# A change to a kernel

A Trainium2 kernel in raw Bass. Each change is traced through the code before it is run; then its result is given, and at the end why.

## The inputs

From the reference program:

~~~python
D_MODEL = 1024
BATCH = 1
SEQ = 256
DEPTH = 1
EPS = 1e-6
CONV_WIDTH = 4
N_BRANCHES = 3
GMLP_WIDTH = D_MODEL
GMLP_GROUPS = 8
GMLP_GROUP_DIM = GMLP_WIDTH // GMLP_GROUPS
GMLP_CHUNK = 128
LRU_WIDTH = D_MODEL
LRU_HEADS = 8
LRU_HEAD_DIM = LRU_WIDTH // LRU_HEADS
LRU_C = 8.0
SSD_WIDTH = D_MODEL
SSD_HEAD_DIM = 64
SSD_HEADS = SSD_WIDTH // SSD_HEAD_DIM
SSD_GROUPS = 4
SSD_HEADS_PER_GROUP = SSD_HEADS // SSD_GROUPS
SSD_STATE = 128
SSD_CHUNK = 128
SSD_CONV_DIM = SSD_WIDTH + 2 * SSD_GROUPS * SSD_STATE
MLP_HIDDEN = 4 * D_MODEL
GMLP_IN = 2 * GMLP_WIDTH
LRU_IN = 2 * LRU_WIDTH
SSD_IN = SSD_WIDTH + SSD_CONV_DIM + SSD_HEADS
GATE_IN = N_BRANCHES * D_MODEL
D_IN = GMLP_IN + LRU_IN + SSD_IN + GATE_IN
SPLIT_POINTS = (GMLP_IN,
                GMLP_IN + LRU_IN,
                GMLP_IN + LRU_IN + SSD_WIDTH,
                GMLP_IN + LRU_IN + SSD_WIDTH + SSD_CONV_DIM,
                GMLP_IN + LRU_IN + SSD_IN)
HEAD_DIM = 64
ATT_HEADS = 8
D_FF = 2816
def setup_inputs(seed=0):
    out = dict(first_inputs(seed))
    for name, value in second_inputs(seed + 1).items():
        if name != "x":
            out[name + "_2"] = value
    return out
def setup_inputs(seed=0):
    import zlib
    import numpy as np
    out = dict(_drawn_inputs(seed))
    spreads = {}
    factors = {'lru_b_r': 8.0,
     'lru_b_i': 6.653,
     'rwkv_w2_2': 2.798,
     'rwkv_k_k_2': 2.768,
     'rwkv_lnx_w_2': 3.679,
     'rwkv_lnx_b_2': 22.2,
     'ffn2_post_g_2': 3.543,
     'attn_out_g_2': 2.824,
     'rwkv_r_k_2': 2.892}
    for name, (base, spread) in spreads.items():
        noise = np.random.default_rng([zlib.crc32(name.encode()), seed]).standard_normal(out[name].shape)
        drawn = base * np.exp(spread * noise) if base else spread * noise
        out[name] = __import__('jax').numpy.asarray(drawn.astype(out[name].dtype))
    for name, factor in factors.items():
        out[name] = (out[name] * factor).astype(out[name].dtype)
    return out
~~~

## The kernel

This version passes the check below. Parts that the changes do not touch are left out, as marked.

~~~python
from contextlib import ExitStack
import numpy as np
import concourse.bass as bass
from concourse import mybir
F32 = mybir.dt.float32
F32R = mybir.dt.float32r
BF16 = mybir.dt.bfloat16
ALU = mybir.AluOpType
ACT = mybir.ActivationFunctionType
AX_X = mybir.AxisListType.X
P = 128
T = 256
D = 1024
KB = D // P
CH = 128
NCH = T // CH
RING = 4
WRING = 6
# ... lines 19 to 21 left out
SSD_HEADS = 16
# ... lines 23 to 25 left out
HD = 64
AB = 4
RC = 64
# ... lines 29 to 49 left out
        self.name, self.dram, self.first, self.n = name, dram, first, n
        self.start, self.slot, self.operand, self.kt, self.lead = start, slot, operand, kt, lead
# ... lines 52 to 54 left out
        self.tile, self.slot = {}, {}
# ... lines 56 to 61 left out
class Plan:
    def __init__(self):
        self.segs, self.mixed, self.tiles, self.rings, self.before = {}, {}, [], [], []
        self.last, self.turn = {}, 0
# ... lines 66 to 69 left out
        self.last[ring] = len(self.rings)
        self.rings.append(ring)
    def product(self, led=None):
# ... lines 73 to 78 left out
        self.last, self.turn = {}, 1
    def seg(self, name, dram, first, n, operand, kt=KB, lead=0, by_token=False, order=None):
        self.segs[name] = Segment(name, dram, first, n, len(self.tiles), len(self.rings), operand, kt, lead)
# ... lines 82 to 150 left out
    def do(self, ins):
        ins.then_inc(self.sem, 1)
        self.n += 1
    def settle(self, back=0):
        self.eng.wait_ge(self.sem, self.n - back)
SMALL_EVENTS = (
    "x_in x_half consts_in late_in lru_w_in step_v step_a sq rms_mm rms_sqrt hi_ready lo_ready tiles_used evacuated "
    "act_out op_ready zeroed taps ssd_silu conv_done dt_mm dt_scaled sp_z sp_act dt_made "
    "xs_tr xs_ev b_tr b_ev cb_mm cbm xdec st_mm st_ev rb_mm e_exp ex_exp mt ce y_mm y_ev "
    "yz gn_sq gn_mm gn_sqrt gn_done "
    "v_stat_mm v_cent v_sq v_sqrt v_scaled v_norm v_tr v_ev gws mix_mm "
    "lru_conv ri_mm ri_sig gated_in lru_at lru_q lru_sqrt "
    "hid_t hid_hi acc_done tok_ev tok_sq tok_sd turned op_hi inv_h inv_wide mean_h h_root gains_in x_gained "
    "rope_in att_in masks_in padded us_in lora_in lora_mm lora_sig g_ev kk_norm kd_in "
    "l_ex decay_exp r_scaled wt_made bonus_in bonus_mm rope_swap rope_ev "
    "vt_tr vt_ev s_mm s_ev s_red s_exp p_tr p_ev o_mm o_ev o_sq o_sqrt o_fin o_tr "
    "v_tok_mm v_tok_ev kka cb_made cbaq_made y_att_ev prod_mm nt_ev nt_in qb_ev ac_ev qc_ev ct_ev bt_ev "
    "tt_first u_mm u_ev t_ev tt_mm tt_ev bonus_ev y_taken "
    "x_mm x_ev sa_mm sa_ev yy_mm ss_mm ss_ev y_sq y_sqrt y_norm y_fm y_inner"
).split()
def allocate(nc, ctx):
# ... lines 172 to 183 left out
    k.tri = sb("tri", [P, P])
    k.blk = sb("block_ones", [P, P])
    k.rs = sb("rs", [P, T])
# ... lines 187 to 193 left out
    k.pre = sb("pre", [P, RING, T])
    k.small = sb("small", [P, 640])
    arena_floats = 22592
    arena_at = -(-nc.sbuf_base // 32) * 32
    k.arena = sb("arena", [P, arena_floats + 6 * KB * T])
    k.operand = {}
    for n, name in enumerate(("A", "B0", "B1")):
        off = arena_at + 4 * (arena_floats + 2 * n * KB * T)
        k.operand[name] = [
            nc.alloc_sbuf_tensor_at(f"operand_{name}_{part}", [P, KB, T], F32R, offset=off + 4 * h * KB * T)
            for h, part in enumerate(("hi", "lo"))]
# ... lines 205 to 211 stand in the diff
    k.turn_bank = [k.bank[2], k.slots[1]]
    k.landed = [ctx.enter_context(nc.semaphore(f"landed{i}")) for i in range(WRING)]
    k.s = {name: ctx.enter_context(nc.semaphore(name)) for name in SMALL_EVENTS}
    k.plan = plan()
    k.segs, k.mixed = k.plan.segs, k.plan.mixed
    k.total = len(k.plan.tiles)
    k.widths = [w for _, _, w in k.plan.tiles]
    k.product = [(k.slots if where == "slot" else k.bank)[i] for where, i in k.plan.rings]
    k.before = k.plan.before
    k.made, n = {}, 0
    for name, blocks, buf in OPERANDS:
# ... lines 223 to 235 left out
    for name, blocks in ACT_SEGMENTS:
        k.act_before[name], n = n, n + blocks
        k.act_after[name] = n
    def region(start, blocks, width=T):
        return k.arena[:, start:start + blocks * width].rearrange("p (b t) -> p b t", b=blocks)
    pad = T + 3
    k.xbc_pad = region(0, 16, pad)
    k.xdt = region(0, NCH, D)
    k.xdec = k.arena[:, 2048:3072]
    k.state = k.arena[:, 3072:4096]
    k.gm_sq = region(0, 8)
    k.xc = region(4144, 16)
# ... lines 248 to 254 stand in the diff
    k.mt = by_pair(16432, T)
    k.ex = by_pair(16432 + 1024, P)
# ... lines 257 to 259 left out
    k.vt = region(4144, NCH, D)
    k.m = region(18480, 8)
    k.cbm = region(18480, NCH * GROUPS, P)
    k.bt = k.arena[:, 18480 + 1024:18480 + 1536]
# ... lines 264 to 269 left out
    k.xb = k.z
# ... lines 271 to 284 left out
    k.qkv = region(7712, 12)
    k.gout = region(3072, 4)
    tail = arena_floats
    k.lw = region(tail + 4096, 8)
    k.bonus = region(tail + 6144, 4)
    k.kk_sq = region(tail + 7168, 4)
    k.kk_wide = region(tail + 7168, 8, P)
# ... lines 292 to 299 stand in the diff
    k.en = region(17952, 8)
    k.kd = region(20000, 8)
    k.cbaq = k.arena[:, tail + 4096:tail + 12288].rearrange("p (w d b t) -> p w d b t", w=4, d=2, b=AB)
    k.att_v = region(tail, NCH, 512)
    k.att_s = region(tail + 1024, 2, 512)
    k.att_p = region(tail + 2048, 2, 512)
    k.att_o = region(tail + 3072, NCH, 512)
# ... lines 307 to 315 left out
    k.xs, k.sa, k.st = units(0), units(512), units(2048)
# ... lines 317 to 335 left out
        self.sp = s[:, 328:368]
        self.ea = s[:, 368:384]
        self.adt = s[:, 384:416]
# ... lines 339 to 362 left out
def sync_program(k, sp, a, out):
    qkv = k.segs["qkv"]
    sp.dma_start(k.x[:, 0:4, :], a["x"][:, 0:4, :]).then_inc(k.s["x_in"], 16)
    for t, (dram, index, w) in enumerate(k.plan.tiles):
        slot = t % WRING
        if t == 1:
            sp.dma_start(k.x[:, 4:8, :], a["x"][:, 4:8, :]).then_inc(k.s["x_half"], 16)
        for what in range(2):
            if t == qkv.start + 4 * what + 10:
# ... lines 372 to 378 stand in the diff
            sp.wait_ge(k.s["tiles_used"], t - WRING + 1)
        sp.dma_start(k.raw[:, slot, 0:w], a[dram][index, :, 0:w]).then_inc(k.landed[slot], 16)
    for i, (m, half) in enumerate(BY_TOKENS):
        cols = slice(512 * half, 512 * half + 512)
        sp.wait_ge(k.s["tok_ev"], 4 * FFN2_P + i + 1)
        sp.dma_start(out[:, m, cols], k.x_tok[:, m, cols]).then_inc(k.s["x_in"], 16)
    sp.wait_ge(k.s["x_in"], 96)
def gpsimd_program(k, pool):
    def low_parts(first, last):
        for t in range(first, last):
            slot, w = t % WRING, k.widths[t]
            pool.wait_ge(k.s["hi_ready"], t + 1)
            for part in (slice(0, w // 2), slice(w // 2, w)):
# ... lines 392 to 394 left out
    before_rwkv = k.segs["out_2"].start
    pool.wait_ge(k.s["lo_ready"], 1)
    low_parts(1, before_rwkv)
# ... lines 398 to 406 stand in the diff
    mm, w_hi, w_lo = k.nc.tensor.matmul, k.whi[:, slot, n], k.wlo[:, slot, n]
    mm(ps, w_hi, op.hi[:, b, :], start=b == 0, stop=False)
    mm(ps, w_hi, op.lo[:, b, :], start=False, stop=False)
    return mm(ps, w_lo, op.hi[:, b, :], start=False, stop=b == blocks - 1)
# ... lines 411 to 418 left out
def tile_product(k, pe, t, n, op, kt, first=False):
    pe.wait_ge(k.s["lo_ready"], t + 1)
    if k.before[n] is not None:
        pe.wait_ge(k.s["evacuated"], k.before[n] + 1)
# ... lines 423 to 425 left out
        last = block_product(k, k.product[n][:, 0:T], t % WRING, op, b, kt)
    last.then_inc(k.s["tiles_used"], 1)
def dense(k, pe, name, after=None):
    seg = k.segs[name]
    op = k.made[seg.operand]
    if seg.lead:
        leading(k, pe, seg.start, seg.slot, op, seg.kt)
    for i in range(seg.lead, seg.n):
        tile_product(k, pe, seg.start + i, seg.slot + i, op, seg.kt, first=i == 0)
        if after:
            after(i)
# ... lines 437 to 442 left out
def token_product(k, pe, t, op, j, n, order, ready=None):
    mm, slot, b = k.nc.tensor.matmul, t % WRING, j % KB
# ... lines 445 to 449 left out
    for m, half in order:
# ... lines 451 to 455 left out
        last = mm(ps, hi, k.wlo[:, slot, cols], start=False, stop=j == n - 1)
# ... lines 457 to 460 left out
def turn(k, pe, p, src, slots_used):
    pe.wait_ge(k.s["evacuated"], slots_used)
    for half in range(2):
# ... lines 464 to 470 left out
def turn_stream(k, pe, p, slots_used, natural=False):
    pe.wait_ge(k.s["evacuated"], slots_used)
    for m, first, last in ((0, 0, KB), (1, 0, KB // 2), (1, KB // 2, KB)):
# ... lines 474 to 479 left out
def column_sums(k, src, blocks, bank, weights=None):
    for b in range(blocks):
        last = k.nc.tensor.matmul(bank, (weights or k.ones)[:], src[:, b, :], start=b == 0, stop=b == blocks - 1)
    return last
def tensor_program(k, pe):
    s, mm, c = k.s, k.nc.tensor.matmul, Small(k)
# ... lines 486 to 489 left out
        last = mm(k.bank[0][:, 0:T], k.ones[:], src[:, b, :], start=b == 0, stop=b == KB - 1)
        if b == KB - 1:
            last.then_inc(s["rms_mm"], 1)
    def sums_behind_first(name, src):
        norm = norms[0]
        norms[0] += 1
        def after(i):
# ... lines 497 to 499 left out
        dense(k, pe, name, after=after)
# ... lines 501 to 508 left out
        last = mm(ps, k.wdt_lo[:, b, :], op.hi[:, b, :], start=False, stop=b == KB - 1)
# ... lines 510 to 519 left out
        ch, half = n // 2, n % 2
# ... lines 521 to 526 left out
    def cb(ch):
        if ch == 0:
            pe.wait_ge(s["xs_ev"], 4)
        else:
            pe.wait_ge(s["b_ev"], 1)
# ... lines 532 to 535 left out
        last.then_inc(s["cb_mm"], 1)
    def states(half):
# ... lines 538 to 541 left out
        last.then_inc(s["st_mm"], 1)
    def ssd_inputs(i):
        if i == 1:
            pe.wait_ge(s["dt_made"], 2)
            mm(k.bank[1][:, 0:32], k.tri[:], c.adt, start=True, stop=True)
            mm(k.bank[1][:, 32:64], k.ones[:], c.adt, start=True, stop=True).then_inc(s["dt_mm"], 1)
# ... lines 548 to 554 left out
        elif i == 5:
            pe.wait_ge(s["xs_ev"], 3)
            for g in range(GROUPS):
                last = k.nc.tensor.transpose(k.bank[2][:, g * P:(g + 1) * P], k.xc[:, 8 + g, 0:P], k.ident[:])
            last.then_inc(s["b_tr"], 1)
# ... lines 560 to 590 stand in the diff
            h, q = 2 * n + i, 64 * i
            mm(y[q:q + 64, 0:P], k.xdt[:, 0, h * 64:h * 64 + 64], k.mt[:, n % 2, i, 0:P], start=True, stop=True)
            mm(y[q:q + 64, P:T], k.xdt[:, 1, h * 64:h * 64 + 64], k.mt[:, n % 2, i, P:T], start=True, stop=False)
            if i == 0:
# ... lines 595 to 601 stand in the diff
    pe.wait_ge(s["act_out"], k.act_after["v"])
    pe.wait_ge(s["y_ev"], 8)
    column_sums(k, k.v, KB, k.bank[2][:, 0:T]).then_inc(s["v_stat_mm"], 1)
    dense(k, pe, "gt")
# ... lines 606 to 609 left out
        ch, half = n // 2, n % 2
# ... lines 611 to 642 left out
    def recurrent_gates(b):
# ... lines 644 to 649 left out
        mm(k.bank[2 + b % 2][:, T:512], k.wi[:, b, :], k.xb[:, b, :], start=True, stop=True).then_inc(s["ri_mm"], 1)
# ... lines 651 to 655 left out
        for two in (order[0:2], order[2:4]):
# ... lines 657 to 671 left out
    def mixed(name, order, scale_behind=None):
# ... lines 673 to 675 left out
        first = m.order[0]
        leading(k, pe, m.tile[first], m.slot[first], op, KB)
        for kind, j in m.order[LEAD:]:
            t, slot = m.tile[kind, j], m.slot[kind, j]
            if kind == "down":
                if j == 0:
                    pe.wait_ge(s["evacuated"], m.slot[first] + LEAD)
# ... lines 683 to 709 left out
    def behind_rwkv(i):
        if i == LEAD:
            stream_scale(True)
        if i == 6:
            pe.wait_ge(s["rope_in"], 48)
            pe.wait_ge(s["lora_in"], 1)
            pe.wait_ge(s["evacuated"], k.segs["rwkv_in"].slot + LEAD)
            lora(0, k.us[:, 12, :], 0, both_rows).then_inc(s["lora_mm"], 1)
        if i == 9:
            pe.wait_ge(s["lora_sig"], 8)
            pe.wait_ge(s["evacuated"], k.segs["rwkv_in"].slot + 2)
            lora(1, k.us[:, 13, :], 0, both_rows).then_inc(s["lora_mm"], 1)
    dense(k, pe, "rwkv_in", after=behind_rwkv)
    pe.wait_ge(s["late_in"], 128)
    def behind_qkv(i):
# ... lines 725 to 732 left out
        if i == 2:
            pe.wait_ge(s["lora_in"], 2)
            lora(2, k.us[:, 14, :], 2, (slice(0, P),)).then_inc(s["lora_mm"], 1)
# ... lines 736 to 743 left out
        if i == 5:
            pe.wait_ge(s["g_ev"], 1)
            pe.wait_ge(s["evacuated"], k.segs["rwkv_in"].slot + 15)
# ... lines 747 to 751 left out
        if i == 7:
            pe.wait_ge(s["v_tok_ev"], 2)
            pe.wait_ge(s["bonus_in"], 1)
# ... lines 755 to 757 left out
            last.then_inc(s["bonus_mm"], 1)
    dense(k, pe, "qkv", after=behind_qkv)
    def values_by_token():
        for ch in range(NCH):
            for b in range(AB):
                if ch == 0 and b in (0, AB - 1):
                    pe.wait_ge(s["evacuated"], k.segs["qkv"].slot + (11 if b == 0 else 12))
# ... lines 765 to 771 left out
        for it in range(NCH):
# ... lines 773 to 786 left out
        for it in range(NCH):
# ... lines 788 to 792 left out
    def attention(p):
        h = p // 2
        if p % 2:
            if 1 <= h <= ATT_HEADS:
                turned_probabilities(h - 1)
# ... lines 798 to 804 stand in the diff
    def attention_by_feature():
# ... lines 806 to 826 left out
    def heads(bank, u, lhs, rhs, start=True, stop=True, shared=False):
# ... lines 828 to 906 left out
    pe.wait_ge(s["evacuated"], k.segs["qkv"].slot + 9)
    attention(0)
    values_by_token()
    pe.wait_ge(s["cbaq_made"], 1)
# ... lines 911 to 995 left out
def vector_evacuate(k, v, name, write, first=0, last=None):
    seg = k.segs[name]
    last = seg.n if last is None else last
    for i, j, q in tiles(last - first):
        n = seg.slot + first + i
        v.wait_ge(k.s["tiles_used"], i + (seg.start + first + 1))
        write(i + first, n, j, q, k.product[n][:, 0:T])
def vector_to_scalar(k, v, name, first=0, last=None):
    base = k.act_before[name]
    def write(i, t, j, q, product):
        if base or i >= RING:
            v.wait_ge(k.s["act_out"], i + (base - RING + 1))
        k.nc.vector.tensor_tensor(k.pre[:, (base + first + j) % RING, :], product, k.rs[:],
                                  ALU.mult).then_inc(k.s["evacuated"], 1)
    vector_evacuate(k, v, name, write, first, last)
def make_operand(k, v, steps, name, first, src, scalar=None):
# ... lines 1012 to 1045 left out
def gated_sum(k, v, steps, gate, first=False):
# ... lines 1047 to 1050 left out
            k.nc.vector.tensor_tensor(m, product, g, ALU.mult).then_inc(k.s["evacuated"], 1)
# ... lines 1052 to 1054 left out
            k.nc.vector.tensor_tensor(m, product, m, ALU.add).then_inc(k.s["evacuated"], 1)
    return write
def merged_sum(k, v, steps, gate):
    op = k.made["merged"]
    v.wait_ge(k.s["tiles_used"], op.free)
    def write(i, t, j, q, product):
# ... lines 1061 to 1066 left out
        from_, hi, lo = by_chunk(product), by_chunk(op.hi[:, i, :]), by_chunk(op.lo[:, i, :])
# ... lines 1068 to 1075 left out
        v.sem_inc(k.s["evacuated"], 1)
        v.sem_inc(k.s["op_ready"], 1)
    return write
def vector_program(k, v):
    s, c, nv = k.s, Small(k), k.nc.vector
    st = Steps(v, s["step_v"])
# ... lines 1082 to 1104 left out
    def padded(dst):
        def write(i, t, j, q, product):
            o = dst[:, at(v, i), 3:3 + T].rearrange("p o t -> p (o t)")
            k.nc.vector.tensor_tensor(o, product, k.rs[:], ALU.mult).then_inc(s["evacuated"], 1)
        return write
# ... lines 1110 to 1128 left out
    nv.tensor_tensor(k.dt_rows[0:16, :], k.bank[1][0:16, 0:T], k.rs[0:16, :], ALU.mult).then_inc(s["dt_scaled"], 1)
    vector_to_scalar(k, v, "v", 0, 3)
    v.wait_ge(s["dt_mm"], 2)
    for ch in range(NCH):
# ... lines 1133 to 1156 left out
    for ch in range(NCH):
# ... lines 1158 to 1163 left out
    vector_to_scalar(k, v, "u", 0, 3)
# ... lines 1165 to 1167 left out
    st.do(nv.tensor_tensor(c.dz, k.bank[1][:, 32:48], c.acs[:, 0:16], ALU.subtract))
    st.settle()
# ... lines 1170 to 1195 stand in the diff
        nv.scalar_tensor_tensor(k.xc[:, b, :], k.xc[:, b, :], col(k, "ssd_d", b), k.bank[2 + b % 2][:, 0:T],
                                ALU.mult, ALU.add).then_inc(s["y_ev"], 1)
        v.wait_ge(s["y_ev"], b + 1)
        nv.tensor_tensor(k.z[:, b, :], k.z[:, b, :], k.xc[:, b, :], ALU.mult).then_inc(s["yz"], 1)
    for n in range(SSD_HEADS // 2):
# ... lines 1201 to 1204 left out
        nv.tensor_tensor(k.ce[:, n % 2], k.xc[:, 12 + g, P:T].unsqueeze(1).to_broadcast([P, 2, P]), k.ex[:, n % 2],
                         ALU.mult).then_inc(s["ce"], 1)
        v.wait_ge(s["e_exp"], n + 1)
        nv.tensor_tensor(k.mt[:, n % 2], k.e[:, n % 2],
                         cbm[:, g].rearrange("p c t -> p (c t)").unsqueeze(1).to_broadcast([P, 2, T]),
# ... lines 1210 to 1218 stand in the diff
        st.settle()
        for b in range(4 * half, 4 * half + 4):
# ... lines 1221 to 1229 left out
    for half in range(2):
# ... lines 1231 to 1242 left out
    nv.tensor_tensor(k.gws, k.gws, k.tri[:].unsqueeze(1).to_broadcast([P, 8, P]), ALU.mult).then_inc(s["gws"], 1)
# ... lines 1244 to 1246 left out
    def halves(name, first, bank):
# ... lines 1248 to 1250 left out
        two = bank[:].rearrange("p (b t) -> p b t", b=2)
# ... lines 1252 to 1254 left out
        nv.tensor_tensor(lo, two, hi.bitcast(F32), ALU.subtract).then_inc(s["op_ready"], 2)
    def mixed_values(n):
        v.wait_ge(s["mix_mm"], n + 1)
        two, bank = slice(2 * n, 2 * n + 2), k.bank[n % 2]
# ... lines 1259 to 1274 left out
    def gated_input(b):
        v.wait_ge(s["ri_sig"], 2 * b + 2)
        nv.tensor_tensor(k.i[:, b, :], k.bank[2 + b % 2][:, T:512], k.xb[:, b, :], ALU.mult).then_inc(s["gated_in"], 1)
# ... lines 1278 to 1280 left out
    def lru(half, step):
        blocks = [slice(4 * half + 2 * n, 4 * half + 2 * n + 2) for n in range(2)]
# ... lines 1283 to 1309 left out
    for i, (half, step) in enumerate(((0, 0), (1, 0), (0, 1), (0, 2), (0, 3))):
        lru(half, step)
        vector_evacuate(k, v, "branch_a", write, i + 3, i + 4)
    for i, (half, step) in enumerate(((0, 4), (0, 5), (1, 1), (1, 2), (1, 3), (1, 4), (1, 5))):
# ... lines 1314 to 1317 left out
    def token_sums(p, dst, start, order, add):
        for i, (m, half) in enumerate(order):
# ... lines 1320 to 1324 left out
            nv.scalar_tensor_tensor(o, ps, add(m), o, ALU.mult, ALU.add).then_inc(s["tok_ev"], 1)
# ... lines 1326 to 1377 left out
    for m, half in BY_TOKENS:
# ... lines 1379 to 1407 left out
    def renew(row):
        for i, (m, half) in enumerate(BY_TOKENS):
# ... lines 1410 to 1412 left out
            if half:
# ... lines 1414 to 1416 left out
                for h in range(2):
                    cols = slice(512 * h, 512 * h + 512)
                    nv.scalar_tensor_tensor(k.x_tok[:, m, cols], k.f_tok[:, m, cols], c.inv[:, m:m + 1],
                                            k.x_tok[:, m, cols], ALU.mult, ALU.add).then_inc(s["tok_ev"], 1)
# ... lines 1421 to 1425 left out
    def ffn(kind, late=None):
        m, act = k.mixed[kind], k.act_before[kind]
        v.wait_ge(s["tiles_used"], k.made[m.hidden].free)
        for j in range(FF2):
            for part, kind_ in enumerate(("gate", "up")):
# ... lines 1431 to 1434 left out
                nv.tensor_tensor(k.pre[:, ring, :], k.product[n][:, 0:T], k.rs[:], ALU.mult).then_inc(s["evacuated"], 1)
                if part == 0 and j:
                    low_of_hidden(m, j - 1)
                if part == 1:
                    v.wait_ge(s["evacuated"], n + 1)
# ... lines 1440 to 1463 left out
    def plain(dst, offset=0):
        def write(i, t, j, q, product):
            o = dst[:, at(v, i), offset:offset + T].rearrange("p o t -> p (o t)")
            nv.tensor_tensor(o, product, k.rs[:], ALU.mult).then_inc(s["evacuated"], 1)
        return write
    first = k.segs["rwkv_in"].slot
    shifted = lambda n: v.wait_ge(s["evacuated"], first + n)
    def shifted_sum(i):
# ... lines 1472 to 1475 left out
        nv.scalar_tensor_tensor(k.us[:, b, :], k.upad[:, b, 2:2 + T], col(k, "rwkv_mu_next_2", b), part,
                                ALU.mult, ALU.add).then_inc(s["evacuated"], 1)
# ... lines 1478 to 1486 left out
    def decay_before():
        st.settle()
        nv.tensor_tensor(wide(k.lx), wide(k.lc), wide(k.lw), ALU.subtract).then_inc(s["l_ex"], 1)
# ... lines 1490 to 1506 left out
    def kk_and_a():
        st.settle()
        v.wait_ge(s["kk_norm"], 8)
        for d in range(2):
            for n in range(2):
                two = wide(k.ia[:, 4 * d + 2 * n:4 * d + 2 * n + 2, :])
# ... lines 1513 to 1515 left out
    def bonus():
        st.settle()
        st.do(nv.tensor_tensor(k.bonus[:], k.kd[:, 0:4, :], k.kd[:, 4:8, :], ALU.add))
        st.settle()
        v.wait_ge(s["r_scaled"], 1)
        st.do(nv.tensor_tensor(k.bonus[:], k.bonus[:], k.turned, ALU.mult))
        st.settle()
# ... lines 1523 to 1528 stand in the diff
    a_, q_ = (k.cbaq[:, n].rearrange("p d b t -> p (d b) t") for n in (2, 3))
    wt = sm[:, 176:208].rearrange("p (u j) -> p u j", u=8)
    def decayed_keys():
        v.wait_ge(s["decay_exp"], 2)
        for d in range(2):
            for n in range(2):
                two = slice(4 * d + 2 * n, 4 * d + 2 * n + 2)
                last = nv.tensor_tensor(wide(a_[:, two, :]), k.bank[n][:], wide(k.lx[:, two, :]), ALU.mult)
        last.then_inc(s["kk_norm"], 1)
# ... lines 1538 to 1543 stand in the diff
        v.wait_ge(s["kk_norm"], 9)
        st.settle()
        v.sem_inc(s["cbaq_made"], 1)
    def grown_keys():
        c_ = k.cbaq[:, 0].rearrange("p d b t -> p (d b) t")
# ... lines 1549 to 1568 stand in the diff
        nv.tensor_tensor(k.upad[:, b, 1:T + 1], k.product[seg.slot + i][:, 0:T], k.rs[:],
                         ALU.mult).then_inc(s["padded"], 1)
# ... lines 1571 to 1574 left out
        elif i == 11:
            decay_scan(1)
# ... lines 1577 to 1584 stand in the diff
        elif i == 2:
# ... lines 1586 to 1594 left out
        elif i == 7:
# ... lines 1596 to 1607 stand in the diff
        if h >= 2:
            v.wait_ge(s["p_tr"], h - 1)
        sc = k.att_s[:, h % 2, :]
        nv.scalar_tensor_tensor(sc, k.score_bank[:], -(HD ** -0.5), wide(k.att_mask), ALU.mult,
# ... lines 1612 to 1615 left out
    def attention_out(h):
# ... lines 1617 to 1621 left out
        nv.tensor_tensor(k.att_o[:, :, h * 64:(h + 1) * 64], k.prob_bank[:, 0:P].rearrange("p (i q) -> p i q", i=2),
                         den.unsqueeze(2).to_broadcast([P, 2, 64]), ALU.mult).then_inc(s["o_ev"], 1)
# ... lines 1624 to 1629 left out
    def attention_root():
# ... lines 1631 to 1634 left out
        nv.tensor_reduce(sm[:, 128:144], sq.rearrange("p (g q) -> p g q", q=64), AX_X, ALU.add).then_inc(s["o_sq"], 1)
    def attention_norm():
# ... lines 1637 to 1640 left out
        nv.tensor_tensor(o, o, sm[:, 160:176].unsqueeze(2).to_broadcast([P, 16, 64]), ALU.mult).then_inc(s["o_fin"], 1)
# ... lines 1642 to 1657 left out
    def first_products(j):
# ... lines 1659 to 1662 left out
        nv.tensor_tensor(nt, units(lane[1]), stack8, ALU.add).then_inc(s["nt_in"], 1)
# ... lines 1664 to 1693 left out
    def outputs(j):
# ... lines 1695 to 1699 left out
        else:
            v.wait_ge(s["y_taken"], NRC // 2)
            nv.tensor_tensor(o, y, o, ALU.add).then_inc(s["y_taken"], 1)
# ... lines 1703 to 1733 left out
    def rwkv_outputs(n, b):
        op, two = k.made["y_mix"], slice(b, b + 2)
# ... lines 1736 to 1747 left out
        last = nv.tensor_tensor(lo, y, hi.bitcast(F32), ALU.subtract)
# ... lines 1749 to 1808 left out
def high_part(k, act, t):
    t += WRING - 1
    if t < k.total:
        slot, w = t % WRING, k.widths[t]
        act.wait_ge(k.landed[slot], 16 * (t // WRING + 1))
        k.nc.scalar.activation(k.whi[:, slot, 0:w], k.raw[:, slot, 0:w], ACT.Copy).then_inc(k.s["hi_ready"], 1)
def scalar_segment(k, act, name, work=None, first=0, last=None):
    seg = k.segs[name]
    last = seg.n if last is None else last
    for i, j, q in tiles(last - first):
        high_part(k, act, seg.start + first + i)
        if work is not None:
            act.wait_ge(k.s["evacuated"], i + (seg.slot + first + 1))
            work(i + first, j, q)
# ... lines 1823 to 1834 left out
def scalar_program(k, act, a):
    s, c, na = k.s, Small(k), k.nc.scalar
    st = Steps(act, s["step_a"])
# ... lines 1838 to 1840 left out
    def first_high(t):
        act.wait_ge(k.landed[t], 16)
        f(k.whi[:, t, :], k.raw[:, t, :], ACT.Copy).then_inc(s["hi_ready"], 1)
    act.wait_ge(s["consts_in"], 16 * CONST_DMAS)
    op = k.made["hn"]
    for half in range(2):
        act.wait_ge(s["x_half" if half else "x_in"], 16)
        for b in range(4 * half, 4 * half + 4):
            f(op.hi[:, b, :], k.x[:, b, :], ACT.Copy, scale=col(k, "norm_mix_g", b)).then_inc(s["op_hi"], 1)
# ... lines 1850 to 1868 left out
    def first_taps(p):
        if p >= 3:
            act.wait_ge(s["conv_done"], p - 2)
        act.wait_ge(s["evacuated"], 2 * p + 2)
# ... lines 1873 to 1877 left out
    def silu(p):
        act.wait_ge(s["conv_done"], p + 1)
        two = slice(2 * p, 2 * p + 2)
        f(k.xc[:, two, :], k.xc[:, two, :], ACT.Silu).then_inc(s["ssd_silu"], 1)
# ... lines 1882 to 1901 left out
    act.wait_ge(s["dt_made"], 1)
# ... lines 1903 to 1922 stand in the diff
                st.do(f(k.e[:, n % 2, i, part], bank[:, i * T + ch * P:i * T + (ch + 1) * P], ACT.Relu,
                        bias=c.acs[:, h:h + 1], scale=-1.0))
        f(k.ex[:, n % 2], bank[:].rearrange("p (h c t) -> p h c t", h=2, c=NCH)[:, :, 1, :],
          ACT.Exp).then_inc(s["ex_exp"], 1)
# ... lines 1927 to 1937 stand in the diff
    for half in range(2):
# ... lines 1939 to 1944 stand in the diff
    for b in range(KB):
        act.wait_ge(s["v_scaled"], b + 1)
        f(k.v[:, b, :], k.v[:, b, :], ACT.Identity, bias=col(k, "gmlp_ln_b", b)).then_inc(s["v_norm"], 1)
    def lru_taps(n):
        if n >= 2:
            act.wait_ge(s["lru_conv"], n - 1)
        act.wait_ge(s["evacuated"], k.segs["xb"].slot + 8)
# ... lines 1952 to 1965 left out
    def v_columns(n):
        act.wait_ge(s["v_tr"], n + 1)
        ch, half = n // 2, n % 2
        f(k.vt[:, ch, half * 512:half * 512 + 512], k.bank[n % 2][:], ACT.Copy).then_inc(s["v_ev"], 1)
# ... lines 1970 to 2000 left out
        for bank in k.bank[2 * half:2 * half + 2]:
# ... lines 2002 to 2034 left out
        for i, (m, half) in enumerate(BY_TOKENS):
# ... lines 2036 to 2042 left out
        for i, (m, half) in enumerate(BY_TOKENS):
# ... lines 2044 to 2063 left out
    for i, (m, half) in enumerate(BY_FEATURES):
# ... lines 2065 to 2089 left out
    for i, (m_, half) in enumerate(BY_FEATURES):
        row_squares(part(k.x_tok, m_, half), c.ss[:, 2 * m_ + half:2 * m_ + half + 1])
    for i, (m_, half) in enumerate(BY_TOKENS):
# ... lines 2093 to 2126 left out
    first = k.segs["rwkv_in"].slot
# ... lines 2128 to 2167 left out
    for i in range(12):
# ... lines 2169 to 2198 left out
        elif i == 6:
            act.wait_ge(s["v_tok_mm"], 1)
            for n in range(2):
                f(k.vtok[:, 2 * n:2 * n + 2].rearrange("p c b v -> p (c b v)"), k.bank[2 + n][:],
                  ACT.Copy).then_inc(s["v_tok_ev"], 1)
    for ch in range(NCH):
        act.wait_ge(s["vt_tr"], ch + 1)
        f(k.att_v[:, ch, :], k.slots[ch][:], ACT.Copy).then_inc(s["vt_ev"], 1)
    def attention_exp(h):
        act.wait_ge(s["s_red"], h + 1)
        for it in range(NCH):
# ... lines 2210 to 2213 left out
    def probabilities(h):
# ... lines 2215 to 2217 left out
        f(k.att_p[:, h % 2, :], k.prob_bank[:], ACT.Copy).then_inc(s["p_ev"], 1)
# ... lines 2219 to 2225 left out
    def attention_root():
        act.wait_ge(s["o_sq"], 1)
        f(sm[:, 144:160], sm[:, 128:144], ACT.Sqrt, bias=k.eps[:, 0:1], scale=1.0 / HD).then_inc(s["o_sqrt"], 1)
# ... lines 2229 to 2234 left out
    def y_root(n):
        c0 = 256 + 32 * n
        act.wait_ge(s["y_sq"], n + 1)
        f(sm[:, c0 + 16:c0 + 24], sm[:, c0 + 8:c0 + 16], ACT.Sqrt, bias=k.eps[:, 1:2],
          scale=1.0 / HD).then_inc(s["y_sqrt"], 1)
    units = lambda bank: bank[:].rearrange("p (u t) -> p u t", u=8)
    def inverse(j, level):
# ... lines 2242 to 2244 left out
        f(k.ttc[j], units(k.lane[j % 2][0]), ACT.Copy).then_inc(s["tt_ev"], 1)
    def by_token(j):
        act.wait_ge(s["prod_mm"], 12 * (j // 2) + 7 + 3 * (j % 2))
        f(k.ctok[j], units(k.lane[j % 2][2]), ACT.Copy).then_inc(s["ct_ev"], 1)
    def by_token_last(j):
        act.wait_ge(s["prod_mm"], (11 + j) if j < 2 else 12 + 10)
        f(k.btok[j], units(k.lane[j % 2][0]), ACT.Copy).then_inc(s["bt_ev"], 1)
    def right_side(j):
        act.wait_ge(s["x_mm"], j + 1)
        f(k.xs, units(k.chain_bank), ACT.Copy).then_inc(s["x_ev"], 1)
    def solution(j):
        act.wait_ge(s["sa_mm"], j + 1)
        f(k.sa, units(k.chain_bank), ACT.Copy).then_inc(s["sa_ev"], 1)
# ... lines 2258 to 2303 left out
def second_constants():
    p, t = np.arange(P), np.arange(T)
# ... lines 2306 to 2312 stand in the diff
    s, r = np.arange(RC)[:, None], np.arange(RC)[None, :]
    by_direction = []
    for d in range(2):
        before = (s < r) if d == 0 else (s > r)
# ... lines 2317 to 2319 left out
    return {
# ... lines 2321 to 2324 left out
        "stack": np.tile(np.eye(RC, dtype=np.float32), (2, 1)),
# ... lines 2326 to 2410 left out
~~~

## The check

Each version is built for the chip and then run in the instruction-level simulator with its race detector on. The run must end, and the outputs must be finite and agree with the reference within bounds. A version can fail by a data race, a semaphore race, a deadlock, NaN or inf, wrong values, a read of memory that it has not written, or a refusal by the build. The simulator fills memory that was never written with NaN and refuses most reads of bytes that still belong to an earlier tile.

## Change 1, to the kernel above

~~~diff
--- before.py
+++ after.py
@@ -205,7 +205,6 @@
     k.slots = [ctx.enter_context(nc.psum_tensor(f"product{i}", [P, 512], F32)) for i in range(RING)]
     k.bank = [ctx.enter_context(nc.psum_tensor(f"bank{i}", [P, 512], F32)) for i in range(4)]
     k.conv_bank = [k.bank[0], k.bank[1], k.bank[3]]
-    k.decay_bank = k.bank[0:2] + k.slots[0:2]
     k.lane = [k.bank[0:3], [k.bank[3]] + k.slots[0:2]]
     k.chain_bank, k.y_bank = k.slots[2], k.slots[3]
     k.score_bank, k.prob_bank = k.chain_bank, k.y_bank
@@ -248,7 +247,7 @@
     k.z = region(8240, 8)
     k.v = region(10288, 8)
     k.u = region(12336, 8)
-    k.xb_pad = region(2048, 8, pad)
+    k.xb_pad = region(arena_floats + 8192, 8, pad)
     k.gt = region(14384, 8)
     k.g = region(16432, 8)
     by_pair = lambda start, width: k.arena[:, start:start + 4 * width].rearrange("p (n h t) -> p n h t", n=2, h=2)
@@ -292,8 +291,9 @@
     k.kk = region(tail + 9216, 4)
     k.reset = k.arena[:, 10784:11808]
     k.turned = region(10784, 4)
+    k.bv = region(1024, 4)
+    k.by_sine = [region(tail + 10240, 4), k.bv]
     k.swapped = [region(6144, 4), k.turned]
-    k.bv = region(1024, 4)
     k.ia = region(11808, 8)
     k.lc = region(13856, 8)
     k.lx = region(15904, 8)
@@ -372,7 +372,7 @@
                 sp.wait_ge(k.s["evacuated"], qkv.slot + 4 * what + 4)
                 if what:
                     sp.wait_ge(k.s["bonus_in"], 1)
-                x, swapped = k.qkv[:, 4 * what:4 * what + 4, :], k.swapped[what]
+                x, swapped = k.by_sine[what], k.swapped[what]
                 for to, from_ in ((0, 32), (32, 0), (64, 96), (96, 64)):
                     sp.dma_start(swapped[to:to + 32], x[from_:from_ + 32]).then_inc(k.s["rope_swap"], 16)
         if t >= WRING:
@@ -398,9 +398,10 @@
     pool.wait_ge(k.s["kka"], 1)
     pool.wait_ge(k.s["decay_exp"], 1)
     pool.wait_ge(k.s["bonus_mm"], 1)
+    pool.wait_ge(k.s["cbaq_made"], 1)
     b_ = k.cbaq[:, 1].rearrange("p d b t -> p (d b) t")
     k.nc.gpsimd.tensor_tensor(b_, k.ia, k.en, ALU.mult).then_inc(k.s["cb_made"], 1)
-    pool.wait_ge(k.s["cbaq_made"], 2)
+    pool.wait_ge(k.s["rope_ev"], 3)
     low_parts(before_rwkv, k.total)
 def block_product(k, ps, slot, op, b, blocks):
     n = slice(b * P, (b + 1) * P)
@@ -560,31 +561,34 @@
         elif i == 6:
             cb(0)
             cb(1)
+            rb(0)
+    def rb(n):
+        if n == 1:
+            pe.wait_ge(s["st_ev"], 1)
+        elif n >= 2:
+            pe.wait_ge(s["e_exp"], n - 1)
+        for i in range(2):
+            h = 2 * n + i
+            for ch in range(NCH):
+                last = mm(k.bank[n % 2][:, i * T + ch * P:i * T + (ch + 1) * P],
+                          c.adt[:, ch * 16 + h:ch * 16 + h + 1].to_broadcast([P, P]), k.tri[:],
+                          start=True, stop=True)
+        last.then_inc(s["rb_mm"], 1)
     dense(k, pe, "u", after=ssd_inputs)
     pe.wait_ge(s["xdec"], 1)
     pe.wait_ge(s["dt_made"], 3)
     states(0)
     pe.wait_ge(s["cbm"], 2)
     states(1)
-    pe.wait_ge(s["st_ev"], 2)
-    def rb(n):
-        if n >= 4:
-            pe.wait_ge(s["e_exp"], n - 3)
-        for i in range(2):
-            h = 2 * n + i
-            for ch in range(NCH):
-                last = mm(k.decay_bank[n % 4][:, i * T + ch * P:i * T + (ch + 1) * P],
-                          c.adt[:, ch * 16 + h:ch * 16 + h + 1].to_broadcast([P, P]), k.tri[:],
-                          start=True, stop=True)
-        last.then_inc(s["rb_mm"], 1)
-    pe.wait_ge(s["evacuated"], k.segs["u"].start + 8)
-    rb(0)
-    rb(1)
-    for n in range(SSD_HEADS // 2):
+    def head_pair(n):
+        if n == 0:
+            rb(1)
         if n + 2 < SSD_HEADS // 2:
             rb(n + 2)
         y = k.bank[2 + n % 2]
-        if n >= 2:
+        if n == 0:
+            pe.wait_ge(s["st_ev"], 2)
+        elif n >= 2:
             pe.wait_ge(s["y_ev"], n - 1)
         pe.wait_ge(s["mt"], n + 1)
         for i in range(2):
@@ -595,7 +599,12 @@
                 pe.wait_ge(s["ce"], n + 1)
             last = mm(y[q:q + 64, P:T], k.state[:, h * 64:h * 64 + 64], k.ce[:, n % 2, i, :], start=False, stop=True)
         last.then_inc(s["y_mm"], 1)
-    dense(k, pe, "xb")
+    def behind_xb(i):
+        if i < 7:
+            head_pair(i)
+        if i == 6:
+            head_pair(7)
+    dense(k, pe, "xb", after=behind_xb)
     for g in range(GROUPS):
         pe.wait_ge(s["gn_sq"], g + 1)
         column_sums(k, k.gn_sq[:, 2 * g:2 * g + 2, :], 2, k.bank[g // 2][:, (g % 2) * T:(g % 2 + 1) * T]).then_inc(s["gn_mm"], 1)
@@ -798,7 +807,7 @@
         else:
             if h < ATT_HEADS:
                 if h % 4 == 0:
-                    pe.wait_ge(s["rope_ev"], h // 4 + 1)
+                    pe.wait_ge(s["rope_ev"], h // 4 + 2)
                 scores(h)
             if 2 <= h < ATT_HEADS + 2:
                 weighted_values(h - 2)
@@ -1170,26 +1179,25 @@
     v.sem_inc(s["dt_made"], 1)
     for n in range(4):
         ch, half = n // 2, n % 2
-        if n == 0:
+        if n == 2:
             vector_to_scalar(k, v, "u", 3, 5)
-        elif n == 2:
-            vector_to_scalar(k, v, "u", 5, 6)
         v.wait_ge(s["xs_tr"], n + 1)
         dt = c.sp[:, ch * 16 + half * 8:ch * 16 + half * 8 + 8].unsqueeze(2).to_broadcast([P, 8, 64])
         nv.tensor_tensor(k.xdt[:, ch, half * 512:half * 512 + 512].rearrange("p (h q) -> p h q", h=8),
                          k.bank[2 + n % 2][:].rearrange("p (h q) -> p h q", h=8), dt,
                          ALU.mult).then_inc(s["xs_ev"], 1)
-    vector_to_scalar(k, v, "u", 6, 7)
+    nv.memset(k.xb_pad[:, :, 0:3], 0.0)
+    vector_to_scalar(k, v, "u", 5, 7)
+    cbm = k.cbm.rearrange("p (g c) t -> p g c t", c=NCH)
+    for ch in range(NCH):
+        v.wait_ge(s["cb_mm"], ch + 1)
+        nv.tensor_tensor(cbm[:, :, ch, :], k.bank[3 - ch][:].rearrange("p (g t) -> p g t", g=4),
+                         k.tri[:].unsqueeze(1).to_broadcast([P, 4, P]), ALU.mult).then_inc(s["cbm"], 1)
     v.wait_ge(s["xs_ev"], 2)
     v.wait_ge(s["sp_act"], 3)
     nv.tensor_tensor(k.xdec.rearrange("p (h q) -> p h q", h=16), k.xdt[:, 0, :].rearrange("p (h q) -> p h q", h=16),
                      c.ds.unsqueeze(2).to_broadcast([P, 16, 64]), ALU.mult).then_inc(s["xdec"], 1)
     vector_to_scalar(k, v, "u", 7, 8)
-    cbm = k.cbm.rearrange("p (g c) t -> p g c t", c=NCH)
-    for ch in range(NCH):
-        v.wait_ge(s["cb_mm"], ch + 1)
-        nv.tensor_tensor(cbm[:, :, ch, :], k.bank[3 - ch][:].rearrange("p (g t) -> p g t", g=4),
-                         k.tri[:].unsqueeze(1).to_broadcast([P, 4, P]), ALU.mult).then_inc(s["cbm"], 1)
     v.wait_ge(s["cbm"], 2)
     def y_out(b):
         v.wait_ge(s["y_mm"], b + 1)
@@ -1210,9 +1218,10 @@
                          ALU.mult).then_inc(s["mt"], 1)
         if n:
             y_out(n - 1)
+        if n < 7:
+            vector_evacuate(k, v, "xb", padded(k.xb_pad), n, n + 1)
     y_out(7)
-    nv.memset(k.xb_pad[:, :, 0:3], 0.0)
-    vector_evacuate(k, v, "xb", padded(k.xb_pad))
+    vector_evacuate(k, v, "xb", padded(k.xb_pad), 7, 8)
     def group_norm(half):
         v.wait_ge(s["gn_sqrt"], half + 1)
         st.do(nv.reciprocal(k.gn_rs[:], k.gn_sd[:, half, :]))
@@ -1523,6 +1532,7 @@
         v.sem_inc(s["bonus_in"], 1)
     def bonus_values():
         v.wait_ge(s["bonus_mm"], 1)
+        v.wait_ge(s["rope_swap"], 128)
         for n in range(2):
             nv.tensor_tensor(k.bv[:, 2 * n:2 * n + 2, :], k.bank[2 + n][:].rearrange("p (b t) -> p b t", b=2),
                              k.us[:, 8 + 2 * n:10 + 2 * n, :], ALU.mult).then_inc(s["bonus_ev"], 1)
@@ -1538,6 +1548,7 @@
     def decayed_queries():
         v.wait_ge(s["decay_exp"], 3)
         v.wait_ge(s["lora_mm"], 3)
+        v.wait_ge(s["rope_swap"], 64)
         for d in range(2):
             st.do(nv.tensor_tensor(q_[:, 4 * d:4 * d + 4, :], k.us[:, 0:4, :], k.lc[:, 4 * d:4 * d + 4, :], ALU.mult))
         v.wait_ge(s["wt_made"], 2)
@@ -1549,20 +1560,19 @@
         v.wait_ge(s["decay_exp"], 1)
         nv.tensor_tensor(c_, k.kd, k.en, ALU.mult).then_inc(s["cbaq_made"], 1)
     bc = lambda x, n: x.unsqueeze(1).to_broadcast([P, n, x.shape[-1]])
-    def rope(what, two=None):
-        blocks = slice(0, 4) if two is None else slice(2 * two, 2 * two + 2)
-        n = blocks.stop - blocks.start
-        x, o = k.qkv[:, 4 * what:4 * what + 4, :][:, blocks, :], k.swapped[what][:, blocks, :]
+    def rotated_in_part(i, t, j, q, product):
+        what, b = i // 4, i % 4
+        st.do(nv.tensor_tensor(k.qkv[:, i, :], product, k.pre[:, 0, :], ALU.mult))
+        nv.tensor_tensor(k.by_sine[what][:, b, :], product, k.pre[:, 1, :], ALU.mult).then_inc(s["evacuated"], 1)
+    def rope(what, first, n):
+        blocks = slice(first, first + n)
         v.wait_ge(s["rope_swap"], 64 * what + 64)
-        st.do(nv.tensor_tensor(x, x, bc(k.pre[:, 0, :], n), ALU.mult))
-        st.do(nv.tensor_tensor(o, o, bc(k.pre[:, 1, :], n), ALU.mult))
-        st.settle()
-        last = nv.tensor_tensor(x, x, o, ALU.add)
-        if what:
-            last.then_inc(s["rope_ev"], 1)
-        else:
-            st.do(last)
+        x = k.qkv[:, 4 * what + first:4 * what + first + n, :]
+        st.settle()
+        nv.tensor_tensor(x, x, k.swapped[what][:, blocks, :], ALU.add).then_inc(s["rope_ev"], 1)
     v.wait_ge(s["rope_in"], 48)
+    for n in range(2):
+        st.do(nv.tensor_tensor(k.pre[:, n, :], k.pre[:, n, :], k.rs[:], ALU.mult))
     for i, b in enumerate(RWKV_ORDER):
         seg = k.segs["rwkv_in"]
         v.wait_ge(s["tiles_used"], seg.start + i + 1)
@@ -1577,8 +1587,9 @@
         elif i == 13:
             decay_before()
     shifted_sum(14)
+    v.wait_ge(s["lora_mm"], 2)
     for i in range(12):
-        vector_evacuate(k, v, "qkv", plain(k.qkv), i, i + 1)
+        vector_evacuate(k, v, "qkv", rotated_in_part if i < 8 else plain(k.qkv), i, i + 1)
         if i == 1:
             kk_floor()
             directed_keys(0)
@@ -1596,12 +1607,12 @@
             decayed_queries()
         elif i == 8:
             bonus_values()
+        elif i == 9:
             grown_keys()
-        elif i == 9:
-            rope(0)
         elif i == 10:
-            rope(1, 0)
-    rope(1, 1)
+            rope(0, 0, 4)
+            rope(1, 0, 2)
+    rope(1, 2, 2)
     v.wait_ge(s["att_in"], 16)
     def attention_scores(h):
         v.wait_ge(s["s_mm"], h + 1)
@@ -1903,20 +1914,18 @@
     f(c.ln, c.u, ACT.Ln).then_inc(s["sp_act"], 1)
     scalar_segment(k, act, "v", v_gelu(3), 3, 8)
     u_gelu = lambda n: scalar_function(k, act, "u", ACT.Gelu_apprx_tanh, k.u, None, n)
-    scalar_segment(k, act, "u", u_gelu(0), 0, 7)
+    scalar_segment(k, act, "u", u_gelu(0), 0, 6)
+    act.wait_ge(s["b_tr"], 1)
+    f(k.bt, k.bank[2][:], ACT.Copy).then_inc(s["b_ev"], 1)
+    scalar_segment(k, act, "u", u_gelu(6), 6, 7)
     act.wait_ge(s["dt_made"], 3)
     f(c.ds, c.dz, ACT.Exp).then_inc(s["sp_act"], 1)
-    act.wait_ge(s["b_tr"], 1)
-    f(k.bt, k.bank[2][:], ACT.Copy).then_inc(s["b_ev"], 1)
-    scalar_segment(k, act, "u", u_gelu(7), 7, 8)
-    for half in range(2):
-        act.wait_ge(s["st_mm"], half + 1)
-        f(k.state[:, half * 512:half * 512 + 512], k.bank[(1, 2)[half]][:], ACT.Copy).then_inc(s["st_ev"], 1)
-    for n in range(SSD_HEADS // 2):
+    scalar_segment(k, act, "u", None, 7, 8)
+    def decays(n):
         act.wait_ge(s["rb_mm"], n + 1)
         if n >= 2:
             act.wait_ge(s["mt"], n - 1)
-        bank = k.decay_bank[n % 4]
+        bank = k.bank[n % 2]
         for i in range(2):
             for ch in range(NCH):
                 h, part = ch * 16 + 2 * n + i, slice(ch * P, (ch + 1) * P)
@@ -1927,11 +1936,18 @@
         st.settle()
         e = k.e[:, n % 2].rearrange("p h t -> p (h t)")
         f(e, e, ACT.Exp, scale=-1.0).then_inc(s["e_exp"], 1)
+    decays(0)
+    for half in range(2):
+        act.wait_ge(s["st_mm"], half + 1)
+        f(k.state[:, half * 512:half * 512 + 512], k.bank[(1, 2)[half]][:], ACT.Copy).then_inc(s["st_ev"], 1)
+    for n in range(1, SSD_HEADS // 2):
+        scalar_segment(k, act, "xb", None, n - 1, n)
+        decays(n)
     act.wait_ge(s["mt"], SSD_HEADS // 2)
     for g in range(GROUPS):
         act.wait_ge(s["yz"], 2 * g + 2)
         f(k.gn_sq[:, 2 * g:2 * g + 2, :], k.z[:, 2 * g:2 * g + 2, :], ACT.Square).then_inc(s["gn_sq"], 1)
-    scalar_segment(k, act, "xb")
+    scalar_segment(k, act, "xb", None, 7, 8)
     for half in range(2):
         act.wait_ge(s["gn_mm"], 2 * half + 2)
         f(k.gn_sd[:, half, :], k.bank[half][:], ACT.Sqrt, bias=k.eps[:, 0:1], scale=1.0 / 256).then_inc(s["gn_sqrt"], 1)
@@ -1939,6 +1955,8 @@
         h4 = slice(4 * half, 4 * half + 4)
         act.wait_ge(s["v_cent"], half + 1)
         f(k.gm_sq[:, h4, :], k.v[:, h4, :], ACT.Square).then_inc(s["v_sq"], 1)
+    act.wait_ge(s["evacuated"], k.segs["u"].slot + 8)
+    u_gelu(7)(7, 0, 0)
     scalar_segment(k, act, "gt", scalar_function(k, act, "gt", ACT.Gelu_apprx_tanh, k.gt))
     act.wait_ge(s["v_stat_mm"], 2)
     f(k.sd[:], k.bank[3][:, 0:T], ACT.Sqrt, bias=k.eps[:, 0:1], scale=1.0 / D).then_inc(s["v_sqrt"], 1)
@@ -2306,7 +2324,7 @@
     half = HD // 2
     inv = (np.float32(10000.0) ** (-np.arange(0, HD, 2, dtype=np.float32) / np.float32(HD))).astype(np.float32)
     ang = (t.astype(np.float32)[None, :] * inv[p % half][:, None]).astype(np.float32)
-    sign = np.where(p % HD < half, -1.0, 1.0).astype(np.float32)[:, None]
+    sign = np.where(p % HD < half, 1.0, -1.0).astype(np.float32)[:, None]
     i, j = t[:, None], t[None, :]
     count = sum(((i - j) % d == 0) & (np.abs(i - j) <= w // 2) for w, d in ((128, 1), (512, 4), (2048, 16)))
     logs = np.where(count > 0, np.log(np.maximum(count, 1)), -1e30).astype(np.float32)
~~~

### Trace

1. The diff in order.
- `decay_bank` goes, so rb products leave slots 0 and 1.
- `xb_pad` moves from float 2048 to tail+8192.
- `by_sine` = [tail+10240, `bv` at 1024].
- The SP swap reads `by_sine`.
- Pool gains a `cbaq_made` 1 wait, and its last wait becomes `rope_ev` 3.
- PE: rb(0) runs inside "u", rb uses `bank[n % 2]`, and head pairs run behind xb tiles. Attention waits `h // 4 + 2`.
- Vector: u evacuation regrouped, cbm before xdec, memset earlier, xb tiles interleaved.
- Vector: rotation at evacuation, `rope(what, first, n)`, waits on `rope_swap` and `lora_mm`, `grown_keys` at i=9.
- Scalar: bt copy after u5, `decays(n)`, last u gelu deferred.
- The sine sign is flipped.

2. Rotation values. Before: x[p]·cos + x[p']·sin·sign[p]. Now `by_sine` holds x[p']·sin·sign'[p'], then is swapped. Angles use `p % half`, equal at p and p', and sign'[p'] = sign[p] because the `np.where` arms exchanged. `rs` enters once, through `k.pre`. The values agree.

3. Is `k.pre` scaled with a ready `rs` and visible? The two multiplies stand just before the loop whose first evacuation reads `k.rs` with no wait for it in between, so `rs` must already be settled. `rope_in` 48 precedes them. Their results are read at qkv i=0; `decay_before` at RWKV i=13 begins with `st.settle()`, which covers both.

4. Space of `by_sine[0]`: tail+10240..11264. cbaq has four parts of 2048 floats from tail+4096, so this is half of q_ (tail+10240..12288). `kk` ends at 10240. q_ is next written in `decayed_queries`, now behind `rope_swap` 64, so the swap has read it. What does `lora_mm` guard? `decayed_queries` waits for 3, the new first write only for 2. If three 512-float weights lie from tail+10240, the first two fill exactly 1024 floats and 2 suffices; the lines placing them are left out, so nothing printed contradicts it.

5. `by_sine[1]` is `bv`, 1024..2048, written from i=4 to 7. `bonus_values` overwrites it at i=8 after `rope_swap` 128. The printed regions alive then, among them qkv 7712..10784, swapped 6144..7168 and turned 10784..11808, are disjoint. The owners of some low regions are left out.

6. Can the 128 wait hang? The second swap stands before tile qkv.start+14. It needs `evacuated` qkv.slot+8, given by i=7, and `bonus_in`, which PE itself waits for behind tile 7. SP's previous tile, start+13, needs `tiles_used` start+8, tiles 0..7. Vector at i=8 has passed those. The first swap needs `evacuated` slot+4 and tile start+9, which needs start+4; i=7 is past it. No cycle.

7. Could the 64 wait be met by increments of both swap sets? The second set can be issued once i=7 is evacuated, so it may overlap the wait in `decayed_queries`. The Trainium skill's DMA page warns that two DMAs in flight on one semaphore can fill an intermediate count. The earlier version waited 64 at i=9, when the second set could equally be in flight, and that passed this detector; this is the same pair of increments on one queue, only waited for sooner. It remains a small risk. The `rope` calls at i=10 come after the 128 wait.

8. `rope_ev`: rope(0,0,4) gives 1, rope(1,0,2) gives 2, rope(1,2,2) gives 3. Head 0 waits 2: all queries and key blocks 0 and 1. Head 4 waits 3. Each block holds two heads, so these suffice. `rope` settles before reading qkv, and the second read of each product carries `evacuated`, behind the first in Vector's FIFO.

9. Pool: `cbaq_made` 1 comes at i=7 and `bonus_mm` behind PE tile 7; neither needs Pool's b_. `rope_ev` 3 needs only qkv tiles, whose low parts precede `before_rwkv`. The wait closes without a cycle.

10. "u" phase. Transposes for xs use banks 2,3,2,3. B's transpose needs `xs_ev` 3, cb(0) to bank 3 needs `xs_ev` 4, cb(1) to bank 2 needs `b_ev`. Vector reaches `xs_ev` 3 after u3 and u4, which need tiles 3 and 4 only. Scalar copies bt after u0..u5; Vector evacuates u5 right after `xs_ev` 4, and tile 5 precedes the transpose. u6 needs tile 6, which precedes cb on PE. cbm then waits `cb_mm`, already reachable. ds needs u6 and `dt_made` 3, both before cbm. xdec follows. No cycle.

11. Banks of rb. rb(0) writes bank 0 after cb; Vector's conv reads precede `xs_ev` 4 in its FIFO. states(0) uses bank 1 after `dt_made` 3, which follows the dz read of bank 1. rb(1) waits `st_ev` 1. rb(2) waits `e_exp` 1, and `decays` reads bank 0 for both e and ex before that. rb(7) waits `e_exp` 6, the last reader of bank 1. y uses bank 2 after `st_ev` 2 and bank 3 after `cbm` 2, which PE waited before states(1). Collisions are excluded.

12. xb interleave. First trip: tile 0, rb(1), rb(2), then `mt` 1. Scalar's decays(0) precedes the state copies, and rb(0) was issued before states, so both move. Vector makes mt 1 and evacuates xb0. Middle, n=4: tile 4 needs xb0 evacuated; head_pair(4) issues rb(6) after `e_exp` 5. decays(4) follows high_part of tile xb.start+3+5, whose load needs `tiles_used` xb.start+3: satisfied. Vector makes mt 5, then y_out(3), then xb4. Last: after tile 6 come pairs 6 and 7; decays(7) needs `tiles_used` xb.start+6. Vector's n=7 evacuates nothing, so pair 7 does not await tile 7. Then y_out(7) and xb7. The chain ends.

13. Group norm sums overwrite banks 0 and 1 after `gn_sq`, which Scalar issues after its decays. Closed.

14. Deferred u7. Its `pre` slot is not used by xb. If gt follows u in the act counts, gt3 takes that slot and Vector waits for `act_out` to include u7. Scalar executes `u_gelu(7)(7, 0, 0)` before the gt segment, with the same i and first as before, after `evacuated` u.slot+8. `scalar_segment` with None still issues high_part for tile 7, and once only.

15. `xb_pad` needs 8·259 = 2072 floats, tail+8192..10264, inside B1 (ends 12288). xdec and state no longer overlap it, which the early memset needs. Whether an operand in B1 is made before the lru convolution ends stands in OPERANDS, left out; hn is in use meanwhile, and its buffer too is unprinted. Both are undecided by the printed lines, and no fault follows.

16. Weighing. No certain failure was found. The riskiest new access is `by_sine[0]` inside q_, closed by the `rope_swap` 64 and `lora_mm` waits; next is `xb_pad` in B1. Remaining risk lies in unprinted layout. The forecast is a pass.

Verdict before the run: it passes the check (chance of passing: 77 in 100).

### Result

The version failed with a semaphore race.

~~~text
SemaphoreRace: SP (I-604) increments semaphore 200:rope_swap from 64 to 80 and is not ordered after DVE (I-5251)'s wait for it >= 64, which can be met by SP (I-590) (incremented it to 16), SP (I-591) (incremented it to 32), SP (I-592) (incremented it to 48), SP (I-593) (incremented it to 64) and also by SP (I-591) (incremented it to 32), SP (I-592) (incremented it to 48), SP (I-593) (incremented it to 64) and this update: on hardware the wait may pass after either.
~~~

## Trying a fix

Step 7 found this and excused it: the wait `rope_swap` >= 64 is the new one in `decayed_queries`, I-590 to I-593 are the first swap, and I-604 starts the second, unordered after it. The second swap must follow that wait; `cbaq_made` 1 marks it.

~~~diff
--- before.py
+++ after.py
@@ -373,4 +373,5 @@
                 if what:
                     sp.wait_ge(k.s["bonus_in"], 1)
+                    sp.wait_ge(k.s["cbaq_made"], 1)
                 x, swapped = k.by_sine[what], k.swapped[what]
                 for to, from_ in ((0, 32), (32, 0), (64, 96), (96, 64)):
~~~

`decayed_queries` increments `cbaq_made` after its 64 wait, so all four later increments follow it. `grown_keys` makes count 2 behind the 128 wait. SP now holds tile `qkv.start + 14` longer; Scalar needs that tile at i=9, while its printed last branch is i=6, so its decay work likely comes earlier and no cycle forms. The remaining risk is a left-out dependency or a fault in the new layout that this race hid. Chance of passing: 77 in 100.

The patched version passed the check.

The patch cures the race by ordering: the second swap set now starts after `decayed_queries` has raised `cbaq_made`. That is more order than the count needs, and gives up the second set's overlap with that work. The second swap need not follow the wait, as the try said it must: an SP wait for `rope_swap` 64 ahead of the second set would order its increments after the counted ones (not run). The pass bears out the forecast, whose "Scalar needs that tile at i=9" rested on left-out lines. It leaves the chip open: the patched version was not run on one. No other printed `rope_swap` wait needs mending.

## Why change 1 failed

An increment that a `>=` wait did not count is safe if it is ordered after the wait or after the increments that the wait counted; I-604 is ordered after neither. The Trainium skill's DMA page denies the second here: completion is not FIFO per issuing engine. With the change, the multiply into `q_` may overwrite `by_sine[0]` during a read; a chip is exposed to wrong rotated queries (not run).

The trace in hindsight. Step 7 dismissed the race: "this is the same pair of increments on one queue, only waited for sooner". It assumed that the earlier kernel's pass at i=9 proved the intermediate count sound, and that a shared queue orders completions. The DMA page it cited denies the second point. Listing SP's guards, `qkv.slot + 4 * what + 4` and `bonus_in`, shows both met before the new wait, with no edge back from it.

The earlier `rope(0)` also waited for 64, and its printed lines show no edge that protects it. Likely an edge in left-out lines protected it; the pass alone leaves the chip question open.

Step 4 had already made the same error with "now behind `rope_swap` 64, so the swap has read it": a partial count does not show that every first-set swap has finished reading. Step 16 then named `rope_swap` 64 among the waits closing the access to `q_`, repeating the error. The total of 128 in steps 5 and 6 holds.

To carry over. When a change adds or moves a wait for part of a semaphore's total, or moves an increment of that semaphore, list every increment that the wait does not count. If one of them can stand in for a counted one and is ordered neither after the wait nor after the increments that the wait counts, the partial count does not show which increments have come, even on one queue and even if a similar wait passed before.
